# A change to a kernel

A Trainium2 kernel in Tile. Each change is traced through the code before it is run; then its result is given, and at the end why.

## The inputs

From the reference program:

~~~python
D_MODEL = 1024
BATCH = 1
SEQ = 512
DEPTH = 1
N_BRANCH = 4
D_MIX = D_MODEL // N_BRANCH
HEAD_A = 64
H_A = D_MIX // HEAD_A
LORA_W = 32
LORA_A = 32
LORA_V = 32
LORA_G = 64
LNX_EPS = 64e-5
CHUNK = 128
GROUP_B = 64
G_B = D_MIX // GROUP_B
CONV_K = 3
GROUP_D = 16
G_D = D_MIX // GROUP_D
N_STATE = 64
D_FF = 4 * D_MODEL
EPS = 1e-6
LN_EPS = 1e-5
A_COLS = 3 * D_MIX + LORA_W + LORA_A + LORA_G
B_COLS = 2 * D_MIX
C_COLS = 3 * D_MIX
D_COLS = D_MIX
GATE_COLS = N_BRANCH * D_MODEL
OFF_B = A_COLS
OFF_C = OFF_B + B_COLS
OFF_D = OFF_C + C_COLS
OFF_G = OFF_D + D_COLS
N_IN = OFF_G + GATE_COLS
DEPTH_2 = 2
HEAD_DIM = 64
N_HEADS_TOTAL = D_MODEL // HEAD_DIM
N_MEM_HEADS = 4
N_MIX_HEADS = N_HEADS_TOTAL - N_MEM_HEADS
D_MIX_2 = N_MIX_HEADS * HEAD_DIM
D_MEMQ = N_MEM_HEADS * HEAD_DIM
MEM_TOKENS = 256
D_FF_2 = 2816
CONV_WIDTH = 3
ROPE_THETA = 10000.0
Q_BLOCK = 128
DILATED_BRANCHES = ((128, 1), (512, 4), (2048, 16))
N_MIXERS = 2
N_A_LAYERS = (DEPTH_2 + 1) // 2
def setup_inputs(seed=0):
    out = dict(first_inputs(seed))
    for name, value in second_inputs(seed + 1).items():
        if name != "x":
            out[name + "_2"] = value
    return out
def setup_inputs(seed=0):
    import zlib
    import numpy as np
    out = dict(_drawn_inputs(seed))
    spreads = {}
    factors = {'rwkv_w2': 8.0,
     'rwkv_a0': 8.0,
     'rwkv_kk': 2.952,
     'rwkv_ka': 2.771,
     'rwkv_lnx_w': 5.404,
     'rwkv_lnx_b': 8.0,
     'sg_ln_w': 5.601,
     'sg_ln_b': 8.0,
     'sg_bs': 3.898,
     's5_a_re': 64.0,
     's5_a_im': 64.0,
     's5_b_re': 64.0,
     's5_b_im': 64.0,
     's5_c_re': 64.0,
     's5_c_im': 64.0,
     's5_log_dt': 64.0,
     'norm_mem_2': 4.68,
     'conv_b_2': 2.759}
    for name, (base, spread) in spreads.items():
        noise = np.random.default_rng([zlib.crc32(name.encode()), seed]).standard_normal(out[name].shape)
        drawn = base * np.exp(spread * noise) if base else spread * noise
        out[name] = __import__('jax').numpy.asarray(drawn.astype(out[name].dtype))
    for name, factor in factors.items():
        out[name] = (out[name] * factor).astype(out[name].dtype)
    return out
~~~

## The kernel

This version passes the check below. Parts that the changes do not touch are left out, as marked.

~~~python
import math
from contextlib import ExitStack, contextmanager, nullcontext
from itertools import chain
import ml_dtypes
import numpy as np
import concourse.bacc as bacc
import concourse.bass as bass
import concourse.tile as tile
from concourse import mybir
from concourse.bass_utils import run_bass_kernel_spmd
F32 = mybir.dt.float32
F32R = mybir.dt.float32r
BF16 = mybir.dt.bfloat16
I32 = mybir.dt.int32
AF = mybir.ActivationFunctionType
OP = mybir.AluOpType
AX = mybir.AxisListType
PSUM = bass.MemoryType.PSUM
DRAM = bass.MemoryType.DRAM
S = 512
D = 1024
KD = 8
EPS = 1e-6
NEG8 = -8e30
DOWN = ((8, 8, 6), (6, 6, 6, 4))
GELU_C = math.sqrt(2.0 / math.pi)
_VEC = [("ada_b", 48), ("norm_mix_g", 8), ("norm_ffn_g", 8), ("final_g", 8), ("rwkv_mu", 7),
# ... lines 28 to 30 left out
VOFF = {}
# ... lines 32 to 35 left out
NVEC = _o
A_ORDER = (6, 2, 0, 4, 3, 1, 5)
SHIFT_AT = 5
PIECES_FIRST, PIECES = 42, 1.3
def _tri(n):
    return np.triu(np.ones((n, n), np.float32))
# ... lines 42 to 74 left out
class _Core:
    WMAX = 1040
    def __init__(self, ctx, tc, dram):
        self.tc, self.nc, self.dram = tc, tc.nc, dram
        pool = lambda **kw: ctx.enter_context(tc.tile_pool(**kw))
        self.const = pool(name="const", bufs=1)
        self.small = pool(name="small", bufs=3)
        self.wpool = pool(name="w", bufs=1)
        self.tag, self.npool = {}, 0
        self.scratch = pool(name="scr", bufs=1, space=DRAM)
        self.tap = lambda name, ap: None
    @contextmanager
    def tags(self, space=None, side=None, **n):
        before = dict(self.tag)
        kw = {} if space is None else {"space": space}
        if side is not None:
            kw["side"] = side
        self.npool += 1
        with self.tc.tile_pool(name=f"p{self.npool}", bufs=1, reuse_waits="tile", **kw) as p:
            self.tag.update({t: (p, c) for t, c in n.items()})
            try:
                yield
            finally:
                self.tag = before
    def g(self, name, tag, dt=F32, shape=(128, 512)):
        p, n = self.tag[tag]
        return p.tile(list(shape), dt, name=name, tag=tag, bufs=n)
    def mm(self, name="mm"):
        return self.g(name, "mm")
    def sm(self, name="sm"):
        return self.g(name, "sm")
    def col(self, name, shape, dt=F32, bufs=3):
        return self.small.tile(list(shape), dt, name=name, tag=f"{name}", bufs=bufs)
    def vec(self, name, j=0, n=1):
        o = VOFF[name] + j
        return self.vecs[:, o:o + n]
    def wload(self, src, kt, cols, tag=None):
        nc, n = self.nc, kt * cols
        raw = self.wpool.tile([128, self.WMAX], F32, name="raw", tag="raw", bufs=4)
        if tag is None:
            hi = self.wpool.tile([128, self.WMAX], F32R, name="whi", tag="whi", bufs=3)
            lo = self.wpool.tile([128, self.WMAX], F32R, name="wlo", tag="wlo", bufs=3)
# ... lines 117 to 123 left out
    def split(self, src, tag, scale=1.0, n=512):
        nc = self.nc
        hi, lo = self.g("hi", tag, F32R), self.g("lo", tag, F32R)
        nc.scalar.activation(hi[:, :n], src, AF.Copy, scale=scale)
        if isinstance(scale, float) and scale == 1.0:
            nc.vector.tensor_tensor(lo[:, :n], src, hi[:, :n].bitcast(F32), OP.subtract)
        else:
            nc.vector.scalar_tensor_tensor(lo[:, :n], src, scale, hi[:, :n].bitcast(F32), OP.mult, OP.subtract)
        self.last = nc.cur_bb.bb.instructions[-1]
        return hi, lo
    def mm3(self, out, w, x, first=True, last=True):
        n, total = 0, 3 * len(w)
        for (wh, wl), (xh, xl) in zip(w, x):
            for a, b in ((wh, xh), (wh, xl), (wl, xh)):
                self.nc.tensor.matmul(out, lhsT=a, rhs=b, start=first and n == 0, stop=last and n == total - 1)
                n += 1
    def proj(self, src, x, kt=8, name="mm", w=None):
        wh, wl = w or self.wload(src, kt, 128)
        out = self.mm(name)
        n = x[0][0].shape[-1]
        order = list(x) if isinstance(x, dict) else range(kt)
        self.mm3(out[:, :n], [(wh[:, k], wl[:, k]) for k in order], [x[k] for k in order])
        return out[:, :n]
    def rsqrt(self, y, x, t):
        v = self.nc.vector
        v.tensor_scalar(y.bitcast(I32), x.bitcast(I32), 1, None, OP.logical_shift_right)
        v.tensor_scalar(y.bitcast(I32), y.bitcast(I32), -1.0, float(0x5F3759DF), OP.mult, OP.add)
        for _ in range(3):
            v.tensor_tensor(t, y, y, OP.mult)
            v.scalar_tensor_tensor(t, t, -0.5, x, OP.mult, OP.mult)
            v.scalar_tensor_tensor(y, t, 1.5, y, OP.add, OP.mult)
    def exp(self, out, x, pool, shape, tag):
        v = self.nc.vector
        n = pool.tile(list(shape), F32, name="ex_n", tag=tag + "n")
        ni = pool.tile(list(shape), I32, name="ex_i", tag=tag + "i")
# ... lines 159 to 169 left out
    def sincos(self, sn, cs, x, pool, shape, tag):
        v = self.nc.vector
        n = pool.tile(list(shape), F32, name="sc_n", tag=tag + "n")
        r2 = pool.tile(list(shape), F32, name="sc_r", tag=tag + "r")
# ... lines 174 to 191 left out
        for _ in range(2):
# ... lines 193 to 196 left out
    def gelu2(self, out, ps, tag, n=512):
        nc = self.nc
        x, sq = self.g("gl_x", tag), self.g("gl_s", tag)
        x, sq = x[:, :n], sq[:, :n]
        nc.scalar.copy(x, ps)
        nc.scalar.activation(sq, ps, AF.Square)
        nc.vector.tensor_scalar(sq, sq, 0.044715, 1.0, OP.mult, OP.add)
        nc.vector.tensor_tensor(sq, sq, x, OP.mult)
        nc.scalar.activation(sq, sq, AF.Tanh, scale=GELU_C)
        nc.vector.scalar_tensor_tensor(out, sq, 1.0, x, OP.add, OP.mult)
    def squares(self, xs, gain=None, tag="rm"):
        nc = self.nc
        acc = self.g("rms_a", tag)
        for k, x in enumerate(xs):
            sq = acc if k == 0 else self.g("rms_q", tag)
            nc.scalar.activation(sq, x, AF.Square, scale=1.0 if gain is None else self.vec(gain, k))
            if k:
                nc.vector.tensor_tensor(acc, acc, sq, OP.add)
        return acc
    def means(self, acc, nb=4, eps=EPS):
        nc = self.nc
        ps = self.sm("rms_p")
        for b in range(nb):
            nc.tensor.matmul(ps[:, b:b + 1], lhsT=acc[:, b * 128:(b + 1) * 128], rhs=self.ones[:, 0:1],
                             start=True, stop=True)
        v = self.col("rms_v", [128, 4])[:, 0:nb]
        nc.vector.tensor_scalar(v, ps[:, 0:nb], 1.0 / D, eps, OP.mult, OP.add)
        return v
    def factors(self, v, name):
        nb = v.shape[-1]
        y = self.small.tile([128, 4], F32, name="rms_y", tag="rms_y" + name, bufs=1)[:, 0:nb]
        self.rsqrt(y, v, self.col("rms_t", [128, 4])[:, 0:nb])
        return y
    def rms(self, xs, name):
        with self.tags(side="right", rm=2):
            y = self.factors(self.means(self.squares(xs)), name)
        return y, self.spread(y)
    def spread(self, y):
        nc, nb = self.nc, y.shape[-1]
        ps = self.sm("spr_p")
        for b in range(nb):
            nc.tensor.matmul(ps[:, b * 128:(b + 1) * 128], lhsT=y[:, b:b + 1].to_broadcast([128, 128]),
                             rhs=self.ident, start=True, stop=True)
        out = self.g("spr", "rs")
        nc.scalar.copy(out[:, 0:nb * 128], ps[:, 0:nb * 128])
        return out
    def consts(self):
        nc, d = self.nc, self.dram
        self.vecs = self.const.tile([128, NVEC], F32, name="vecs")
        nc.gpsimd.dma_start(self.vecs, d["vecs"])
        self.ones = self.const.tile([128, 2], F32, name="ones")
        nc.vector.memset(self.ones, 1.0)
    def tables(self):
        nc = self.nc
        self.ident = self._ld("k_ident", [128, 128], nc.sync)
        self.tri = self._ld("k_tri", [128, 128], nc.sync)
        self.blk = self._ld("k_blk", [128, 128], nc.sync)
        self.identb = self._ld("k_identb", [128, 128], nc.sync, dt=BF16)
        self.causal = self._ld("k_causal", [128, 128], nc.sync, dt=BF16)
    def _ld(self, name, shape, eng, pool=None, dt=F32):
        t = (pool or self.const).tile(shape, dt, name=name)
        eng.dma_start(t, self.dram[name])
        return t
def _dot(K, raw, src, row, out, scale=1.0, after=None):
    K.nc.sync.dma_start(raw, src)
    with K.tc.issue_after(after) if after is not None else nullcontext():
        K.nc.vector.tensor_tensor_reduce(raw, raw, row, scale, 0.0, OP.mult, OP.add, out)
def _ada(K, cols, tag=None, after=None):
    for j in cols:
        if tag is None:
            raw = K.wpool.tile([128, K.WMAX], F32, name="raw", tag="raw", bufs=4)[:, 0:1024]
        else:
            raw = K.g("ada_w", tag, shape=(128, 1024))
        _dot(K, raw, K.dram["ada_w"][j], K.c_row, K.modv[:, j:j + 1], 0.5, after)
        if j % 4 == 3:
            m = K.modv[:, j - 3:j + 1]
            K.nc.vector.tensor_tensor(m, m, K.vec("ada_b", j - 3, 4), OP.add)
        yield
def _row(K, col, halves):
    for q in range(2):
        ps = K.sm("row_p")
        for b in range(4):
            K.nc.tensor.matmul(ps[:, b * 128:(b + 1) * 128], lhsT=col[:, 4 * q + b:4 * q + b + 1].to_broadcast([128, 128]),
                               rhs=K.ident, start=True, stop=True)
        K.nc.scalar.copy(halves[q], ps)
def _load(K, name, rows, tag):
    tiles = []
    for k in range(rows):
        t = K.g(f"{name}{k}", tag)
        K.nc.sync.dma_start(t, K.dram[name][k])
        tiles.append(t)
    return tiles
def _start(K):
    nc, V = K.nc, K.nc.vector
    K.modv = K.const.tile([128, 48], F32, name="modv")
    K.c_row = K.g("c_row", "cr", shape=(128, D))
    c = K.g("c", "e4", shape=(128, D))
    nc.sync.dma_start(c, K.dram["c"].partition_broadcast(128))
    nc.scalar.activation(K.c_row, c, AF.Tanh, scale=0.5)
    V.scalar_tensor_tensor(K.c_row, K.c_row, 1.0, c, OP.add, OP.mult)
    g1 = K.const.tile([128, 8], F32, name="g1")
    x, K.h, K.ahead = [], [], []
    for q in range(2):
        ks = slice(4 * q, 4 * q + 4)
        for _ in _ada(K, range(8 + 4 * q, 12 + 4 * q), "e4"):
# ... lines 302 to 313 left out
    K.split_1 = K.last
# ... lines 315 to 317 left out
    K.factored = nc.cur_bb.bb.instructions[-1]
    return x, g1, K.spread(y)
def _start_shift(K, x, g1, rs):
    nc, V = K.nc, K.nc.vector
    for _ in _ada(K, range(8), "e4", K.factored):
# ... lines 323 to 331 left out
    K.last = nc.cur_bb.bb.instructions[-1]
    return h
def _memory(K):
    nc = K.nc
    mem = _load(K, "mem", 4, "mem")
    acc = K.g("mem_a", "rm")
    for j in range(4):
        sq = K.g("mem_q", "rm")
# ... lines 340 to 345 left out
    K.mem_rc = K.const.tile([128, 2], F32, name="mem_rc")
    K.mem_rs = K.const.tile([128, 256], F32, name="mem_rs")
    y = K.factors(K.means(acc, 2), "mem")
    rs = K.spread(y)
    nc.vector.tensor_copy(K.mem_rc, y)
    nc.vector.tensor_copy(K.mem_rs, rs[:, 0:256])
    K.mem_kv = {}
# ... lines 353 to 366 left out
def _mem_kv(K, l, mh):
    nc, d = K.nc, K.dram
    scr = K.scratch.tile([2, 128, 512], F32, name=f"kv_scr{l}")
# ... lines 370 to 372 left out
        ps = K.proj(d["w_mem_kv_2"][l, i], mh)
# ... lines 374 to 385 left out
    K.mem_kv[l] = scr
def _head_rsqrt(K, sq, scale, eps, guard, name):
    nc = K.nc
    pc = K.sm("hr_c")
# ... lines 390 to 405 left out
def _wkv(K, i, la, r2, k2, v2, ya):
    nc, V, A, T = K.nc, K.nc.vector, K.nc.scalar, K.nc.tensor
    c3 = lambda t: t.rearrange("p (n c) -> p n c", n=8)
    ci = slice(i * 128, (i + 1) * 128)
    def heads(name, src):
        hl = K.split(src, "rw")
        yield
        ps = K.sm(name)
        for j in range(2):
            T.matmul(ps, lhsT=K.blkr, rhs=hl[j], start=j == 0, stop=j == 1)
        return ps
    ps = K.sm("z")
    T.matmul(ps, lhsT=K.lora[0:96, 0, ci], rhs=la[0][0:96], start=True, stop=True)
    ld = K.g("ld", "rw")
    A.activation(ld, ps, AF.Tanh, bias=K.w0h[:, i:i + 1], scale=0.5)
    V.tensor_scalar(ld, ld, 1.0, -0.5 * math.exp(-0.5), OP.add, OP.mult)
    ps = K.sm("z")
    T.matmul(ps, lhsT=K.lora[0:96, 1, ci], rhs=la[1][0:96], start=True, stop=True)
    a = K.g("a", "rw")
    A.activation(a, ps, AF.Tanh, bias=K.a0h[:, i:i + 1], scale=0.5)
    V.tensor_scalar(a, a, 0.5, 0.5, OP.mult, OP.add)
    ps = K.sm("z")
    T.matmul(ps, lhsT=K.lora[:, 2, ci], rhs=la[2], start=True, stop=False)
    for r in range(2):
        T.matmul(ps, lhsT=K.lora[96:128, r, ci], rhs=la[r][96:128], start=False, stop=r == 1)
# ... lines 431 to 433 left out
    L = K.g("L", "rw")
# ... lines 435 to 444 left out
    A.activation(em, Lm, AF.Exp, scale=-1.0)
    V.tensor_tensor(e0, Lm, ld, OP.subtract)
    A.activation(e0, e0, AF.Exp)
    kk, sq = K.g("kk", "rw"), K.g("sq", "rw")
# ... lines 449 to 459 left out
    ps = yield from heads("bon", bt)
# ... lines 461 to 474 left out
    H = [slice(0, 64), slice(64, 128)]
    m3 = lambda j, n: K.masks[:, j:j + 1].to_broadcast([128, n, 64])
    def tokens(src, dst):
        ps = K.sm("tok")
        for q in range(4):
            T.transpose(ps[:, q * 128:(q + 1) * 128], src(q), K.ident)
        p4 = ps.rearrange("p (q h c) -> p q h c", q=4, h=2)
        for z in range(2):
            for h in range(2):
                A.copy(dst[H[h], z::2], p4[H[z], :, h])
    vt, kt = c3(K.g("vt", "rw")), c3(K.g("kt", "rw"))
# ... lines 486 to 509 left out
    ps = K.sm("a")
# ... lines 511 to 523 left out
        ps = K.sm("pu")
# ... lines 525 to 546 left out
    ps = K.sm("akv")
# ... lines 548 to 554 left out
        ps = K.sm("pq")
# ... lines 556 to 565 left out
        ps = K.sm("pbr")
# ... lines 567 to 578 left out
        ps = K.sm("st")
# ... lines 580 to 602 left out
    ps = yield from heads("om", o)
    V.scalar_tensor_tensor(oc, ps, -1.0 / 64, o, OP.mult, OP.add)
    yield
    sq = K.g("sq", "rw")
# ... lines 607 to 614 left out
def _wkv_consts(K, pool, la):
    nc = K.nc
    K.w0h = pool.tile([128, 4], F32, name="w0h")
    nc.vector.tensor_scalar(K.w0h, K.vec("rwkv_w0", 0, 4), 0.5, None, OP.mult)
    K.a0h = K.w0h[:, 2:4]
    K.ka1 = pool.tile([128, 2], F32, name="ka1")
    nc.vector.tensor_scalar(K.ka1, K.vec("rwkv_ka", 0, 2), -1.0, 1.0, OP.mult, OP.add)
    K.blkr = pool.tile([128, 128], F32R, name="blkr")
# ... lines 623 to 625 left out
    K.lora = pool.tile([128, 3, 256], F32R, name="lora_s")
# ... lines 627 to 630 left out
    st = [K.g("la_s0", "rk", F32R)] + [pool.tile([128, S], F32R, name=f"la_s{j}") for j in (1, 2)]
# ... lines 632 to 639 left out
    K.masks = masks.rearrange("p (m c) -> p m c", m=9)
    K.eye64 = pool.tile([128, 64], F32, name="eye64")
    nc.vector.tensor_copy(K.eye64[0:64], K.ident[0:64, 0:64])
    nc.vector.tensor_copy(K.eye64[64:128], K.ident[64:128, 64:128])
    K.seg = pool.tile([128, S], F32, name="seg")
# ... lines 645 to 647 left out
def _rwkv(K, x, g1, rs):
    nc, d = K.nc, K.dram
    tiles = []
    for i, j in enumerate(A_ORDER):
        ps = K.proj(d["w_in"][j], K.h, w=K.ahead.pop(0) if K.ahead else None)
        p = K.g("rp", "rk")
        nc.scalar.copy(p, ps)
        tiles.append(p)
        if i == SHIFT_AT:
            h = _start_shift(K, x, g1, rs)
    K.h = h
    return tiles
def _rwkv_shift(K, ps, rs):
    nc, d, V = K.nc, K.dram, K.nc.vector
    row = [K.g("sh_row", "yd") for _ in range(2)]
    _row(K, K.modv, row)
    part = K.const.tile([128, 2, 7], F32, name="rk_sp")
# ... lines 665 to 669 left out
    mu, mu1 = K.vec("rwkv_mu", 0, 7), K.const.tile([128, 7], F32, name="mu1")
    V.tensor_scalar(mu1, mu, -1.0, 1.0, OP.mult, OP.add)
    sv = K.const.tile([128, 2, 7], F32, name="rk_sv")
# ... lines 673 to 678 left out
        nc.scalar.activation(out, p, AF.Identity, bias=sv[:, 0, j:j + 1], scale=mu1[:, j:j + 1])
# ... lines 680 to 688 left out
    return la, [tiles[1:4], tiles[4:7]]
def _merge(K, b, outs, acc, ada, halves=None):
    nc, d = K.nc, K.dram
    name = ("rwkv_out", "sg_out", "conv_out", "s5_glu_w")[b]
# ... lines 693 to 700 left out
        for _ in range(1 if first else 2):
# ... lines 702 to 708 left out
        nc.scalar.activation(th, gp, AF.Tanh, scale=0.5)
# ... lines 710 to 746 left out
def _sg_branch(K, after):
    nc, d = K.nc, K.dram
    with K.tc.tile_pool(name="sgp", bufs=1, side="right") as sp:
        lnw = sp.tile([128, 2, 256], F32, name="sg_ln")
        bs = sp.tile([128, 2, 128], F32, name="sg_bs")
# ... lines 752 to 787 left out
        K.sg_normed = nc.cur_bb.bb.instructions[-1]
# ... lines 789 to 804 left out
    return out
def _cmul(V, ore, oim, are, aim, bre, bim, t, conj=False):
    add, sub = (OP.add, OP.subtract) if conj else (OP.subtract, OP.add)
    V.tensor_tensor(ore, are, bre, OP.mult)
    V.tensor_tensor(t, aim, bim, OP.mult)
    V.tensor_tensor(ore, ore, t, add)
    V.tensor_tensor(oim, aim, bre, OP.mult)
    V.tensor_tensor(t, are, bim, OP.mult)
    V.tensor_tensor(oim, oim, t, OP.subtract if conj else OP.add)
def _s5_setup(K, sp):
    nc, d, V = K.nc, K.dram, K.nc.vector
# ... lines 816 to 821 left out
    t8 = lambda n: sp.tile([128, 8], F32, name=n)
# ... lines 823 to 830 left out
    pw = sp.tile([128, 2, 8, 9], F32, name="s5_pw")
    t = sp.tile([128, 8, 8], F32, name="s5_t")
# ... lines 833 to 856 left out
    bb = sp.tile([128, 2, 8, 16], F32, name="s5_bb")
    tb = sp.tile([128, 8, 16], F32, name="s5_tb")
    ex = lambda z: z.unsqueeze(2).to_broadcast([128, 8, 16])
    _cmul(V, bb[:, 0], bb[:, 1], b4[:, 0], b4[:, 1], ex(q), ex(qi), tb)
    return dict(pr=pr, pi=pi, bb=bb, c4=c4, mag=mag, sn=sn, cs=cs, s=s)
def _s5_tables(K, sp, z):
    nc, V = K.nc, K.nc.vector
    pr, pi, bb, c4, mag, sn, cs, s = (z[n] for n in ("pr", "pi", "bb", "c4", "mag", "sn", "cs", "s"))
    t8 = lambda n: sp.tile([128, 8], F32, name=n)
    Q = [K.g(f"s5_Q{x}", "e4", shape=(128, 8, 128)) for x in range(2)]
# ... lines 867 to 869 left out
    w = [128, 8, 8, 16]
    pk = lambda z, o: z[:, :, o:o + 8].unsqueeze(3).to_broadcast(w)
    mk = lambda z: z.unsqueeze(2).to_broadcast(w)
    _cmul(V, v4(Q[0]), v4(Q[1]), pk(pr, 0), pk(pi, 0), mk(bb[:, 0]), mk(bb[:, 1]), v4(tq))
    _cmul(V, v4(W2[0]), v4(W2[1]), pk(pr, 1), pk(pi, 1), mk(c4[:, 0]), mk(c4[:, 1]), v4(tq))
    V.tensor_scalar(W2[1], W2[1], -1.0, None, OP.mult)
    cb = K.g("s5_cb", "e", shape=(128, 2, 8, 32))
    nc.gpsimd.memset(cb, 0.0)
    for h in range(2):
        hs = slice(h * 64, (h + 1) * 64)
        V.tensor_copy(cb[hs, 0, :, h * 16:(h + 1) * 16], c4[hs, 0])
        V.tensor_scalar(cb[hs, 1, :, h * 16:(h + 1) * 16], c4[hs, 1], -1.0, None, OP.mult)
    QT = [K.g(f"s5_QT{x}", "e4", shape=(128, 8, 128)) for x in range(2)]
    for x in range(2):
        for q4 in range(2):
            ps = K.sm("s5q")
            for p in range(4):
                nc.tensor.transpose(ps[:, p * 128:(p + 1) * 128], Q[x][:, 4 * q4 + p], K.ident)
            nc.scalar.copy(QT[x][:, 4 * q4:4 * q4 + 4].rearrange("p a b -> p (a b)"), ps)
    ps = K.sm("s5k")
    for p in range(8):
        for x in range(2):
            nc.tensor.matmul(ps[:, p * 32:(p + 1) * 32], lhsT=Q[x][:, p], rhs=cb[:, x, p], start=x == 0, stop=x == 1)
    kt = sp.tile([128, 256], F32, name="s5_kt")
    nc.scalar.copy(kt, ps[:, 0:256])
    scr = K.scratch.tile([128, 256], F32, name="s5_scr")
    nc.gpsimd.dma_start(scr, kt)
    ti = [K.g(f"s5_ti{x}", "e4", shape=(128, 4, 256)) for x in range(2)]
    toe = [K.g(f"s5_toe{x}", "e4", shape=(128, 8, 128)) for x in range(2)]
    for x in range(2):
        nc.gpsimd.memset(ti[x], 0.0)
        for j in range(4 * x + 4):
            i0, o = max(j - 4 * x, 0), (7 - j) * 16
            nc.gpsimd.dma_start(ti[x][o:o + 16, i0:4],
                                scr.rearrange("(k c) f -> c k f", c=16)[:, 4 * x + i0 - j:4 * x + 4 - j])
        for y in range(2):
# ... lines 906 to 908 left out
    for _ in range(3):
# ... lines 910 to 915 left out
    tp = sp.tile([128, 8, 32], F32, name="s5_tp")
# ... lines 917 to 921 left out
    while n < 63:
        m = min(n, 63 - n)
        last = lambda z: ph[z][:, :, n:n + 1].to_broadcast([128, 8, m])
        _cmul(V, ph[0][:, :, n + 1:n + m + 1], ph[1][:, :, n + 1:n + m + 1], ph[0][:, :, 1:m + 1],
              ph[1][:, :, 1:m + 1], last(0), last(1), tp[:, :, 0:m])
        n += m
    rr = K.g("s5_rr", "e", shape=(128, 8, 64))
    V.tensor_copy(rr, mag.unsqueeze(2).to_broadcast([128, 8, 64]))
    V.memset(rr[:, :, 0:1], 0.0)
    return dict(W2=W2, toe=toe, QT=QT, ph=ph, rr=rr)
def _s5_branch(K, tab):
    nc, d, V, T = K.nc, K.dram, K.nc.vector, K.nc.tensor
    ud = []
    for i in range(2):
        u = K.g(f"s5u{i}", "e")
        nc.scalar.copy(u, K.proj(d["w_in"][17 + i], K.h))
        ud.append(u)
    ut = [K.g(f"s5_ut{i}", "e4", shape=(128, 8, 8, 16)) for i in range(2)]
    for i in range(2):
        for q in range(2):
            ps = K.sm("s5b")
            for jj in range(4):
                T.transpose(ps[0:64, jj * 128:(jj + 1) * 128], ud[i][:, 4 * q + jj:S:8], K.ident)
            for jj in range(4):
                j = 4 * q + jj
                nc.scalar.copy(ut[i][0:64, :, 7 - j],
                               ps[0:64, jj * 128:(jj + 1) * 128].rearrange("p (g c) -> p g c", g=8))
    ub = K.g("s5_ub", "e4", shape=(128, 16, 64))
    for q in range(2):
        ps = K.sm("s5c")
        for g in range(8):
            T.transpose(ps[:, g * 64:(g + 1) * 64], ut[q][0:64, g].rearrange("p k c -> p (k c)"),
                        K.ident[0:64, 0:64])
        nc.scalar.copy(ub[:, 8 * q:8 * q + 8].rearrange("p g n -> p (g n)"), ps)
    bps = []
    for x in range(2):
        ps = K.sm("s5w")
        for p in range(8):
            for h in range(2):
                T.matmul(ps[h * 64:(h + 1) * 64, p * 64:(p + 1) * 64], lhsT=tab["QT"][x][:, p, h * 64:(h + 1) * 64],
                         rhs=ub[:, 2 * p + h], start=True, stop=True)
        b = K.g(f"s5_b{x}", "e", shape=(128, 8, 64))
        nc.scalar.copy(b.rearrange("p g n -> p (g n)"), ps)
        bps.append(b)
    ph = tab["ph"]
    z = [K.g(f"s5_z{x}", "e", shape=(128, 8, 64)) for x in range(2)]
    t = K.g("s5_tz", "yd", shape=(128, 8, 64))
    _cmul(V, z[0], z[1], bps[0], bps[1], ph[0], ph[1], t, conj=True)
    f = lambda q: q.rearrange("p g n -> p (g n)")
    for x in range(2):
# ... lines 972 to 974 left out
    for x in range(2):
        nc.gpsimd.memset(xb[x], 0.0)
        for h in range(2):
            hs = slice(h * 64, (h + 1) * 64)
            V.tensor_copy(xb[x][hs, :, h, 1:64], z[x][hs, :, 0:63])
    yb = K.g("s5_yb", "e4", shape=(128, 16, 64))
    for q in range(2):
        ps = K.sm("s5y")
        for p in range(4):
            pp = 4 * q + p
            o = ps[:, p * 128:(p + 1) * 128]
            for x in range(2):
                T.matmul(o, lhsT=tab["W2"][x][:, pp], rhs=xb[x][:, pp].rearrange("p a n -> p (a n)"), start=x == 0,
                         stop=False)
            for h in range(2):
                T.matmul(o[:, h * 64:(h + 1) * 64], lhsT=tab["toe"][q][:, 2 * p + h], rhs=ub[:, 2 * pp + h], start=False,
                         stop=h == 1)
        nc.scalar.copy(yb[:, 8 * q:8 * q + 8].rearrange("p g n -> p (g n)"), ps)
    yt = [K.g(f"s5_yt{i}", "e4", shape=(128, 8, 8, 16)) for i in range(2)]
    for q in range(4):
        ps = K.sm("s5d")
        for g in range(4):
            T.transpose(ps[0:64, g * 128:(g + 1) * 128], yb[:, 4 * q + g], K.ident)
        nc.scalar.copy(yt[q // 2][0:64, :, 4 * (q % 2):4 * (q % 2) + 4].rearrange("p i g c -> p g i c"),
                       ps[0:64].rearrange("p (g i c) -> p g i c", g=4, i=8))
    out = []
    for i in range(2):
        ps = K.sm("s5e")
        for j in range(8):
            T.transpose(ps[:, j:S:8], yt[i][0:64, j].rearrange("p g c -> p (g c)"), K.ident[0:64, 0:64])
        y = K.g("s5yy", "e")
        V.scalar_tensor_tensor(y, ud[i], K.vec("s5_d", i), ps, OP.mult, OP.add)
        K.tap(f"yd{i}", y)
        g2 = K.g("s5g", "e")
# ... lines 1009 to 1011 left out
def _first_block(K):
    nc, d = K.nc, K.dram
    with ExitStack() as mix:
        tags = lambda **n: mix.enter_context(K.tags(**n))
        tags(h=16, y=8, yd=4, rk=8, cr=1)
        tags(space=PSUM, mm=3, sm=5)
        tags(side="right", tm=2)
        ada = _ada(K, range(16, 48))
        with K.tags(e=9, e4=8):
            with K.tc.tile_pool(name="s5", bufs=1) as sp:
                x, g1, rs = _start(K)
                tiles = _rwkv(K, x, g1, rs)
                last = K.last
                with K.tc.issue_after(K.split_1):
                    z = _s5_setup(K, sp)
                yc = _conv_branch(K)
                yb = _sg_branch(K, last)
                acc = [K.g(f"acc{m}", "xr") for m in range(8)]
                for _ in _merge(K, 2, yc, acc, ada):
                    pass
                la, pairs = _rwkv_shift(K, tiles, rs)
                with K.tc.issue_after(last):
                    tab = _s5_tables(K, sp, z)
            yd = _s5_branch(K, tab)
        with K.tags(rw=16, rw4=4), K.tc.tile_pool(name="rwc", bufs=1) as cp:
            la = _wkv_consts(K, cp, la)
            ya, mg = [], []
            fill = chain(_merge(K, 1, yb, acc, ada), _merge(K, 3, yd, acc, ada), ada)
            for _ in range(PIECES_FIRST):
                next(fill, None)
# ... lines 1042 to 1045 left out
        for _ in fill:
            pass
        tags(mg=16)
        for _ in _merge(K, 0, ya, acc, ada, mg):
            pass
        for m in range(8):
            K.tap(f"acc{m}", acc[m])
        K.xr = _load(K, "x", 8, "xr")
        for m in range(8):
# ... lines 1055 to 1057 left out
def _feed_forward(K):
    nc, d, V = K.nc, K.dram, K.nc.vector
    mem = _memory(K)
    mh = _mem_halves(K, 1, mem, "o")
    _, rs = K.rms(K.xr, "ff")
    g2 = K.const.tile([128, 8], F32, name="g2c")
    V.scalar_tensor_tensor(g2, K.modv[:, 32:40], 1.0, K.vec("norm_ffn_g", 0, 8), OP.add, OP.mult)
    h = []
    for k in range(KD):
        hf, sh = K.g("hf2", "t"), K.modv[:, 24 + k:25 + k]
        V.scalar_tensor_tensor(hf, K.xr[k], g2[:, k:k + 1], rs, OP.mult, OP.mult)
        hi, lo = K.g("hi", "x", F32R), K.g("lo", "x", F32R)
        nc.scalar.activation(hi, hf, AF.Identity, bias=sh)
        V.scalar_tensor_tensor(lo, hf, sh, hi.bitcast(F32), OP.add, OP.subtract)
        h.append((hi, lo))
# ... lines 1073 to 1087 left out
    gg = K.const.tile([128, 8], F32, name="gg")
    V.tensor_tensor(gg, K.vec("final_g", 0, 8), K.vec("norm_mix_2", 0, 8), OP.mult)
    x = [K.split(K.xr[k], "x", gg[:, k:k + 1]) for k in range(KD)]
    s1, s2 = K.squares(K.xr), K.squares(K.xr, "final_g")
    m1, m2 = K.means(s1), K.means(s2, eps=0.0)
    r1 = K.factors(m1, "f1")
    t = K.col("rms_t", [128, 4])
    V.tensor_tensor(t, r1, r1, OP.mult)
    V.tensor_tensor(m2, m2, t, OP.mult)
    V.tensor_scalar(m2, m2, EPS, None, OP.add)
    r2 = K.factors(m2, "f2")
    V.tensor_tensor(r2, r2, r1, OP.mult)
    rs2, rs1 = K.spread(r2), K.spread(r1)
    _mem_kv(K, 0, mh)
    for m in range(8):
        V.scalar_tensor_tensor(K.xr[m], K.xr[m], K.vec("final_g", m), rs1, OP.mult, OP.mult)
        K.tap(f"x1_{m}", K.xr[m])
    return x, r2, rs2
H = (slice(0, 64), slice(64, 128))
def _stack_q(K, q):
    nc, out = K.nc, []
    for h in range(2):
        s = K.g("sq", "st", F32R)
        nc.scalar.activation(s[H[h]], q[H[h]], AF.Copy)
        nc.vector.tensor_tensor(s[H[1 - h]], q[H[h]], s[H[h]].bitcast(F32), OP.subtract)
        out.append(s)
    return out
def _stack_k(K, k, n=512):
    nc = K.nc
    his, los = [], []
    for h in range(2):
        hi, lo = K.g("skh", "st", F32R), K.g("skl", "st", F32R)
        for x in (h, 1 - h):
            nc.scalar.activation(hi[H[x], :n], k[H[h]], AF.Copy)
        for x in (h, 1 - h):
            nc.vector.tensor_tensor(lo[H[x], :n], k[H[h]], hi[H[h], :n].bitcast(F32), OP.subtract)
        his.append(hi)
        los.append(lo)
    return his, los
def _attend(K, q, k, nk, vals, add=None, diag=None):
    nc, T, V, A = K.nc, K.nc.tensor, K.nc.vector, K.nc.scalar
    po = K.g("po", "po")
    kh, kl = k
    pts = []
    for half in range(2):
# ... lines 1133 to 1135 left out
        for h in range(2):
            for qb in range(2 * half, 2 * half + 2):
# ... lines 1138 to 1140 left out
                c = slice(qb * 128, (qb + 1) * 128)
                T.matmul(ps[:, 0:w], lhsT=q[h][:, c], rhs=kh[h][:, 0:w], start=True, stop=False)
                T.matmul(ps[:, 0:w], lhsT=q[h][:, c], rhs=kl[h][:, 0:w], start=False, stop=diag is None)
                if diag is not None:
                    T.matmul(ps[:, n - 128:n], lhsT=K.identb, rhs=diag, start=False, stop=True)
                p = K.g("p", "p")
                nm, l = K.col("at_m", [128, 1], bufs=4), K.col("at_l", [128, 1], bufs=4)
                if add is not None:
                    V.tensor_tensor_reduce(p[:, 0:n], ps[:, 0:n], add(h, qb, n), -0.125, 3.0e38, OP.add, OP.min, nm)
                    A.activation(p[:, 0:n], p[:, 0:n], AF.Exp, bias=nm, scale=-1.0, accum_out=l)
                else:
                    V.tensor_reduce(nm, ps[:, 0:n], AX.X, OP.max)
                    V.tensor_scalar(nm, nm, -0.125, None, OP.mult)
                    A.activation(p[:, 0:n], ps[:, 0:n], AF.Exp, bias=nm, scale=0.125, accum_out=l)
                V.reciprocal(l, l)
                if (qb + h) % 2:
                    V.tensor_scalar(p[:, 0:n], p[:, 0:n], l, None, OP.mult)
                else:
                    A.activation(p[:, 0:n], p[:, 0:n], AF.Copy, scale=l)
                pp = K.g("pT", "pT")
                for b in range(n // 128):
                    T.transpose(pp[:, b * 128:(b + 1) * 128], p[:, b * 128:(b + 1) * 128], K.ident)
                src, dst = pp[:, 0:n].rearrange("p (b x) -> p b x", x=128), pt[:, h, 0:n // 128, qb % 2]
                if (qb + h) % 2:
                    A.copy(dst, src)
                else:
                    V.tensor_copy(dst, src)
    last = None
    for half in (1, 0):
        pt, nkb = pts[half]
        for b in range(nkb):
            q0 = max(b - 2 * half, 0) if nk is None else 0
            for h in (1, 0):
                with K.tc.issue_after(last) if last is not None else nullcontext():
                    T.matmul(po[H[h], (2 * half + q0) * 128:(2 * half + 2) * 128], lhsT=vals(b, h),
                             rhs=pt[:, h, b, q0:2], start=b == 0, stop=b == nkb - 1)
                last = nc.cur_bb.bb.instructions[-1]
    return po
def _values(K, x, src, widths, rs):
# ... lines 1180 to 1182 left out
    for ch, w in enumerate(widths):
        for b in range(4):
            if b == 0:
                wl = [K.wload(src[ch, kc], 4, w) for kc in range(2)]
            ps = K.mm("vt")
            K.mm3(ps[:, 0:w], [tuple(t[:, b * 128:(b + 1) * 128] for t in x[k]) for k in range(8)],
                  [(wl[k // 4][0][:, k % 4], wl[k // 4][1][:, k % 4]) for k in range(8)])
            nc.scalar.activation(out[:, b, c:c + w], ps[:, 0:w], AF.Copy, scale=rs[:, b:b + 1])
        c += w
    return out
def _forget(K, v):
    nc, V = K.nc, K.nc.vector
    with K.tc.tile_pool(name="fg", bufs=1) as fp:
        sh = [128, 4, 12]
        t = lambda n: fp.tile(sh, F32, name=n)
        bf = fp.tile([128, 12], F32, name="bf")
        nc.gpsimd.dma_start(bf, K.dram["b_forget_2"].partition_broadcast(128))
        z, x, e, s, p, lf = (t("fg_" + n) for n in ("z", "x", "e", "s", "p", "l"))
        V.tensor_tensor(z, v[:, :, 768:780], bf.unsqueeze(1).to_broadcast(sh), OP.add)
        V.tensor_scalar(x, z, -1.0, None, OP.mult)
        V.tensor_tensor(x, x, z, OP.min)
        K.exp(e, x, fp, sh, "fge")
        V.tensor_scalar(s, e, 2.0, None, OP.add)
        V.reciprocal(s, s)
        V.tensor_tensor(s, s, e, OP.mult)
        V.tensor_tensor(x, s, s, OP.mult)
# ... lines 1209 to 1214 left out
        ps = K.sm("fgc")
        for b in range(4):
            nc.tensor.matmul(ps[0:12, b * 128:(b + 1) * 128], lhsT=lf[:, b], rhs=K.tri, start=True, stop=b == 0)
            for a in range(b):
                nc.tensor.matmul(ps[0:12, b * 128:(b + 1) * 128], lhsT=lf[:, a],
                                 rhs=K.ones[:, 0:1].to_broadcast([128, 128]), start=False, stop=a == b - 1)
        c = fp.tile([12, S], F32, name="fg_c")
        nc.scalar.activation(c, ps[0:12], AF.Copy, scale=-8.0)
        scr = K.scratch.tile([12, S], F32, name="fg_scr")
        nc.gpsimd.dma_start(scr, c)
    def pair(i):
        cn = [K.g("cn", "cn") for _ in range(2)]
        for h in range(2):
            nc.gpsimd.dma_start(cn[h], scr[2 * i + h].partition_broadcast(128))
        return cn
    return pair
def _mix(K, l, x, rc, rs):
    nc, d, V, A = K.nc, K.dram, K.nc.vector, K.nc.scalar
    src = d["w_in_dil_2" if l else "w_in_fox_2"]
    def feature_tile(j, rope=False):
        ps = K.proj(src[j], x)
        t = K.g("qk", "t")
        if not rope:
            V.tensor_tensor(t, ps, rs, OP.mult)
            return t
        sw = K.g("sw", "t")
        for o in (0, 64):
            A.copy(sw[o:o + 32], ps[o + 32:o + 64])
            A.copy(sw[o + 32:o + 64], ps[o:o + 32])
        V.tensor_tensor(t, ps, cos, OP.mult)
        V.tensor_tensor(sw, sw, sin, OP.mult)
        V.tensor_tensor(t, t, sw, OP.add)
        return t
    outs = {}
    mk, mv = K.g("mk", "mkv", shape=(128, 2, 256)), K.g("mv", "mkv", shape=(128, 2, 256))
    nc.scalar.dma_start(mk.rearrange("p a b -> p (a b)"), K.mem_kv[l][0])
    nc.scalar.dma_start(mv.rearrange("p a b -> p (a b)"), K.mem_kv[l][1])
    v = _values(K, x, d["w_dil_v_2" if l else "w_fox_v_2"], (256,) * 3 if l else (260,) * 3, rc)
    if l == 0:
        forget = _forget(K, v)
        diag = K.causal
    else:
        dil = K.g("dil", "dil", shape=(128, 1280))
        nc.gpsimd.dma_start(dil, d["k_dil"])
        cos, sin = K.g("cos", "cn"), K.g("sin", "cn")
        nc.gpsimd.dma_start(cos, d["k_cos"])
        nc.gpsimd.dma_start(sin, d["k_sin"])
        V.tensor_tensor(cos, cos, rs, OP.mult)
        V.tensor_tensor(sin, sin, rs, OP.mult)
    for i in range(2):
        q = feature_tile(12 + i)
        sk = _stack_k(K, mk[:, i], 256)
        po = _attend(K, _stack_q(K, q), sk, 256, lambda b, h: mv[:, b, (2 * i + h) * 64:(2 * i + h + 1) * 64])
        outs[6 + i] = K.split(po, "ao")
    for i in range(6):
        q, k = feature_tile(i, l == 1), feature_tile(6 + i, l == 1)
        vals = lambda b, h: v[:, b, (2 * i + h) * 64:(2 * i + h + 1) * 64]
        if l == 0:
            cn = forget(i)
            po = _attend(K, _stack_q(K, q), _stack_k(K, k), None, vals, lambda h, qb, n: cn[h][:, 0:n], diag)
        else:
            off = lambda qb: 64 * qb * (qb + 1)
            po = _attend(K, _stack_q(K, q), _stack_k(K, k), None, vals, lambda h, qb, n: dil[:, off(qb):off(qb) + n])
        outs[i] = K.split(po, "ao")
    for m in range(8):
        ps = K.proj(d["w_out_2"][l, m], outs)
        V.tensor_tensor(K.xr[m], K.xr[m], ps, OP.add)
        K.tap(f"xm{l}_{m}", K.xr[m])
def _finish(K, out, f, w):
    nc, V = K.nc, K.nc.vector
    n, nb = 256, 2
    def scale(q, rs, m):
        c = slice(q * n, q * n + n)
        r = K.g("fin_y", "t").rearrange("p (m c) -> p m c", m=2)
        for i in range(2):
            V.tensor_tensor(r[:, i], K.xr[m + i][:, c], rs[:, 0:n], OP.mult)
        nc.sync.dma_start(out[m:m + 2, :, c].rearrange("m p c -> p m c"), r)
    rs = None
    for q in range(2):
        c = slice(q * n, q * n + n)
        with K.tags(side="right", rm=2):
            acc = K.g("fin_a", "rm")[:, 0:n]
            for m in range(8):
                ps = K.mm("fin")[:, 0:n]
                K.mm3(ps, [(w[m][0][:, k], w[m][1][:, k]) for k in range(len(f))], [(h[:, c], e[:, c]) for h, e in f])
                x = K.xr[m][:, c]
                V.tensor_tensor(x, x, ps, OP.add)
                K.tap(f"xf1_{m}_{q}", x)
                sq = acc if m == 0 else K.g("fin_q", "rm")[:, 0:n]
                nc.scalar.activation(sq, x, AF.Square)
                if m:
                    V.tensor_tensor(acc, acc, sq, OP.add)
                nc.scalar.activation(x, x, AF.Copy, scale=K.vec("norm_final_2", m))
                if q and 3 <= m < 7:
                    scale(0, rs, 2 * (m - 3))
            y = K.factors(K.means(acc, nb), f"fin{q}")
        rs = K.sm("fin_r")
        for b in range(nb):
            nc.tensor.matmul(rs[:, b * 128:(b + 1) * 128], lhsT=y[:, b:b + 1].to_broadcast([128, 128]), rhs=K.ident,
                             start=True, stop=True)
    for m in range(0, 8, 2):
        scale(1, rs, m)
def _conv_ffn(K, l, x, rs, out):
    nc, d, V, A = K.nc, K.dram, K.nc.vector, K.nc.scalar
    def conv(j):
        ps = K.proj(d["w_up_2"][l, j], x)
        u, c = K.g("u", "t"), K.g("cv", "t")
        tap = lambda t: K.vec("conv_w_2", (l * 3 + t) * 44 + j)
        V.tensor_tensor(u, ps, rs, OP.mult)
        A.activation(c, u, AF.Identity, bias=K.vec("conv_b_2", l * 44 + j), scale=tap(2))
        V.scalar_tensor_tensor(c[:, 1:], u[:, 0:S - 1], tap(1), c[:, 1:], OP.mult, OP.add)
        V.scalar_tensor_tensor(c[:, 2:], u[:, 0:S - 2], tap(0), c[:, 2:], OP.mult, OP.add)
        return c
    def ups(j0, kt):
        f = []
        for j in range(j0, j0 + kt):
            val, gt = conv(j), conv(22 + j)
            th = K.g("cth", "t")
            A.activation(th, gt, AF.Tanh, scale=0.5)
            V.scalar_tensor_tensor(th, th, 1.0, gt, OP.add, OP.mult)
            V.tensor_tensor(th, th, val, OP.mult)
            f.append(K.split(th, "o", 0.5))
        return f
    def down(j0, f):
        for m in range(8):
            ps = K.proj(d[f"w_down_2_{l}_{j0}"][m], f, len(f))
            V.tensor_tensor(K.xr[m], K.xr[m], ps, OP.add)
    starts = [sum(DOWN[l][:i]) for i in range(len(DOWN[l]))]
    late = None
    for i, (j0, kt) in enumerate(zip(starts, DOWN[l])):
        f = ups(j0, kt)
        if l == 1 and i == len(starts) - 2:
            late = j0, f
        elif l == 1 and i == len(starts) - 1:
            down(*late)
            w = d[f"w_down_2_{l}_{j0}"]
            halves = [K.wload(w[m], kt, 128, "x") for m in range(8)]
            _finish(K, out, f, halves)
        else:
            down(j0, f)
    if l == 0:
        for m in range(8):
            K.tap(f"xf{l}_{m}", K.xr[m])
def _layer(K, l, out, normed=None):
    if normed is not None:
        x, rc, rs = normed
    else:
        x = [K.split(K.xr[k], "x", K.vec("norm_mix_2", 8 * l + k)) for k in range(KD)]
        rc, rs = K.rms(K.xr, f"m{l}")
    with K.tags(ao=16, p=3, pt2=2, pt4=1, cn=2 if l else 4, v=1, mkv=2, st=8, **({"dil": 1} if l else {})):
        _mix(K, l, x, rc, rs)
    x = [K.split(K.xr[k], "x", K.vec("norm_ffn_2", 8 * l + k)) for k in range(KD)]
    _, rs = K.rms(K.xr, f"f{l}")
    with K.tags(o=24):
        _conv_ffn(K, l, x, rs, out)
def emit(tc, dram, out, tap=None, upto=9):
    with ExitStack() as ctx:
        K = _Core(ctx, tc, dram)
        ctx.enter_context(K.tags(rs=2))
        if tap is not None:
            K.tap = tap
        K.consts()
        ctx.enter_context(K.tags(side="right", xr=8))
        _first_block(K)
        with K.tags(space=PSUM, mm=3, sm=2, pT=2, po=1), K.tags(x=16, t=4):
            with K.tags(o=24), K.tags(side="right", mem=4, mkv=2, rm=4):
                normed = _feed_forward(K)
            if upto > 1:
                _layer(K, 0, out, normed)
            if upto > 2:
                _layer(K, 1, out)
def _slabs(w, kt, cols):
    k, n = w.shape
    a = w.reshape(kt, 128, n // cols, cols).transpose(2, 1, 0, 3)
    return np.ascontiguousarray(a).reshape(n // cols, 128, kt * cols)
def _halves(w, cols):
    k, n = w.shape
    a = w.reshape(2, 4, 128, n // cols, cols).transpose(3, 0, 2, 1, 4)
    return np.ascontiguousarray(a).reshape(n // cols, 2, 128, 4 * cols)
def _columns(v):
    return np.asarray(v).reshape(-1, 128).T
def _arrays(a):
# ... lines 1397 to 1435 left out
    r["b_forget_2"] = np.ascontiguousarray(a["b_forget_2"][0])
    vec = {n: a[n] for n, _ in _VEC}
    r["vecs"] = np.concatenate([_columns(vec[n]) for n, _ in _VEC], 1)
    return {k: np.ascontiguousarray(v) for k, v in r.items()}
def kernel(**inputs):
    arrays = _arrays(inputs)
    nc = bacc.Bacc("TRN2", target_bir_lowering=False, num_devices=1)
    dram = {n: nc.dram_tensor(n, v.shape, mybir.dt.from_np(v.dtype), kind="ExternalInput").ap()
            for n, v in arrays.items()}
    out = nc.dram_tensor("out", (8, 128, S), F32, kind="ExternalOutput").ap()
    with tile.TileContext(nc) as tc:
        emit(tc, dram, out)
    r = run_bass_kernel_spmd(nc, [arrays], core_ids=[0])
    return np.ascontiguousarray(r.results[0]["out"].reshape(D, S).T).reshape(1, S, D)
~~~

## The check

Each version is built for the chip and then run in the instruction-level simulator with its race detector on. The run must end, and the outputs must be finite and agree with the reference within bounds. A version can fail by a data race, a semaphore race, a deadlock, NaN or inf, wrong values, a read of memory that it has not written, or a refusal by the build. The simulator fills memory that was never written with NaN and refuses most reads of bytes that still belong to an earlier tile. Tile gives a tile its slot at its first write; tiles of one tag take their slots in the order in which the code first writes them, while other ready work may be reordered; a deadlock over slots is found when the kernel is built. The race detector takes semaphore waits and drains, with what follows from them, as order. Queue order serves between TensorE's matmuls and transposes, except in the row-tile case below; on another engine it does not order a compute instruction's write after an earlier compute instruction's read, whatever the distance. It also counts as data races, when nothing orders them, two engines on one PSUM bank and 32-partition quadrant, reads included; two matmuls from different row tiles of one tiling mode into one bank and quadrant; and two Pool instructions in which different Q7 cores both read or both write the same 16 partitions, the cores being counted from each operand's start partition. A wait on an engine's compute instruction covers its earlier compute instructions. Most reads of SBUF or PSUM bytes last written under another tensor's name are refused, padding included.

## Change 1, to the kernel above

~~~diff
--- before.py
+++ after.py
@@ -1281,19 +1281,33 @@
         V.tensor_tensor(K.xr[m], K.xr[m], ps, OP.add)
         K.tap(f"xm{l}_{m}", K.xr[m])
 def _finish(K, out, f, w):
-    nc, V = K.nc, K.nc.vector
+    nc, V, A, T = K.nc, K.nc.vector, K.nc.scalar, K.nc.tensor
     n, nb = 256, 2
-    def scale(q, rs, m):
+    eps = K.ones[:, 1:2]
+    V.memset(eps, EPS)
+    def scale(q, rs, m, own=False):
         c = slice(q * n, q * n + n)
         r = K.g("fin_y", "t").rearrange("p (m c) -> p m c", m=2)
         for i in range(2):
-            V.tensor_tensor(r[:, i], K.xr[m + i][:, c], rs[:, 0:n], OP.mult)
-        nc.sync.dma_start(out[m:m + 2, :, c].rearrange("m p c -> p m c"), r)
+            (nc.gpsimd if own else V).tensor_tensor(r[:, i], K.xr[m + i][:, c], rs[:, 0:n], OP.mult)
+        (A if own else nc.sync).dma_start(out[m:m + 2, :, c].rearrange("m p c -> p m c"), r)
+    def factors(sums, name):
+        v, t = (K.col(f"rms_{a}", [128, 4])[:, 0:nb] for a in "vt")
+        y = K.small.tile([128, 4], F32, name="rms_y", tag="rms_y" + name, bufs=1)[:, 0:nb]
+        for b in range(nb):
+            A.activation(y[:, b:b + 1], sums[b][:, 0:1], AF.Sqrt, bias=eps, scale=1.0 / D)
+            V.tensor_scalar(v[:, b:b + 1], sums[b][:, 0:1], 1.0 / D, EPS, OP.mult, OP.add)
+        V.reciprocal(y, y)
+        V.tensor_tensor(t, y, y, OP.mult)
+        V.scalar_tensor_tensor(t, t, -0.5, v, OP.mult, OP.mult)
+        V.scalar_tensor_tensor(y, t, 1.5, y, OP.add, OP.mult)
+        return y
     rs = None
     for q in range(2):
         c = slice(q * n, q * n + n)
-        with K.tags(side="right", rm=2):
+        with K.tags(side="right", rm=3):
             acc = K.g("fin_a", "rm")[:, 0:n]
+            sums = [K.g("rms_p", "pT") for _ in range(nb)]
             for m in range(8):
                 ps = K.mm("fin")[:, 0:n]
                 K.mm3(ps, [(w[m][0][:, k], w[m][1][:, k]) for k in range(len(f))], [(h[:, c], e[:, c]) for h, e in f])
@@ -1301,18 +1315,25 @@
                 V.tensor_tensor(x, x, ps, OP.add)
                 K.tap(f"xf1_{m}_{q}", x)
                 sq = acc if m == 0 else K.g("fin_q", "rm")[:, 0:n]
-                nc.scalar.activation(sq, x, AF.Square)
-                if m:
+                A.activation(sq, x, AF.Square)
+                if 0 < m < 7:
                     V.tensor_tensor(acc, acc, sq, OP.add)
-                nc.scalar.activation(x, x, AF.Copy, scale=K.vec("norm_final_2", m))
+                if m >= 6:
+                    for b in range(nb):
+                        T.matmul(sums[b][:, 0:1], lhsT=(acc if m == 6 else sq)[:, b * 128:(b + 1) * 128],
+                                 rhs=K.ones[:, 0:1], start=m == 6, stop=m == 7)
+                A.activation(x, x, AF.Copy, scale=K.vec("norm_final_2", m))
                 if q and 3 <= m < 7:
                     scale(0, rs, 2 * (m - 3))
-            y = K.factors(K.means(acc, nb), f"fin{q}")
+            y = factors(sums, f"fin{q}")
         rs = K.sm("fin_r")
         for b in range(nb):
-            nc.tensor.matmul(rs[:, b * 128:(b + 1) * 128], lhsT=y[:, b:b + 1].to_broadcast([128, 128]), rhs=K.ident,
-                             start=True, stop=True)
-    for m in range(0, 8, 2):
+            T.matmul(rs[:, b * 128:(b + 1) * 128], lhsT=y[:, b:b + 1].to_broadcast([128, 128]), rhs=K.ident,
+                     start=True, stop=True)
+    own = K.g("fin_s", "t")
+    A.copy(own[:, 0:n], rs[:, 0:n])
+    scale(1, own, 6, own=True)
+    for m in range(0, 6, 2):
         scale(1, rs, m)
 def _conv_ffn(K, l, x, rs, out):
     nc, d, V, A = K.nc, K.dram, K.nc.vector, K.nc.scalar
~~~

### Trace

1. Hunks in order.
 - Head of `_finish`: aliases `A`, `T`; `eps = K.ones[:, 1:2]` is overwritten by `V.memset(eps, EPS)`. Buffer: const tile `ones` [128,2].
 - `scale`: an `own` flag moves the two multiplies to Pool and the store to the ACT queue. Buffers: `fin_y` (tag t), `K.xr`, `out`.
 - New local `factors`: ACT Sqrt and a Vector affine read `sums[b]`, then reciprocal and one Newton step. Tags `rms_v`, `rms_t`, `rms_yfin{q}`.
 - `rm=2` becomes `rm=3`; `sums` is two tiles of PSUM tag `pT`.
 - Loop: adds stop at m=6; matmuls into `sums` at m=6 and m=7; `K.means` is gone, and with it one `sm` tile per q.
 - Tail: `own` (tag t) is a copy of `rs`; m=6 is scaled on Pool first, then m=0,2,4 on Vector.

2. Does overwriting column 1 of `ones` damage another reader? The printed readers, `means` and `_forget`, use `K.ones[:, 0:1]`. Any hidden reader sits earlier in the program, since `_finish` is the last call of layer 1's feed-forward. Tile orders the memset after such reads by its access history. The column was already written by `nc.vector.memset(self.ones, 1.0)`, and `eps` is the same tensor under the same name. The Sqrt readers come after the memset in code, so they get 1e-6. Column 0, the matmul operand, stays 1.0.

3. Is the sum complete? Run q=0, n=256. At m=0, `sq = acc`, and Square writes acc. At m=1 `fin_q` is slot 2, with acc+=sq1. At m=2 it is slot 3. At m=3 it returns to slot 2, which is free after the m=1 add. At m=6, `0 < m < 7` holds, so acc contains squares 0..6; only then do the matmuls read acc[:,0:128] and acc[:,128:256] with `start=True, stop=False`. At m=7 no add is made; sq7 goes in with `start=False, stop=True`. Total = 7+1 squares. Each is squared before `A.activation(x, x, AF.Copy, ...)` rescales x, and Tile keeps that write behind the Square's read. The sum is right.

4. Do the accumulation groups disturb each other? `sums[0]` and `sums[1]` are separate [128,512] fp32 tiles, 2 KiB each, one bank each. The PSUM skill page says that a start clears the bits of the whole bank over the written quadrants; here nothing else shares the bank. Between m=6 and m=7 the `mm` products go to the `mm` banks. The second matmul has the same column 0 and all 128 partitions, so it adds. Only `[:, 0:1]` is read, which is written. Closed.

5. PSUM slots: mm 3 + sm 2 + pT 2 + po 1 = 8 banks, unchanged. Could `pT` deadlock? Last attention tiles are finished before, being evacuated into `pt`. q=0 takes both slots at m=6; the readers in `factors` depend on m=7 only. q=1's `sums` are first written at q=1, m=6, and wait for those readers. The q=0 factors do not depend on any q=1 write, so no cycle. `tile()` being called before m=0 takes no slot. `sm`: fin_r of q=0 and fin_r of q=1, two tiles over two slots. Fine.

6. Could ACT and Vector collide on a `sums[b]` bank? `A.activation(y[:, b:b+1], sums[b][:, 0:1], AF.Sqrt...)` and `V.tensor_scalar(v..., sums[b]...)` are two reads of one bank with no data edge. The chip would raise a collision for read against read. Tile tracks by bank and serialises any two engines on one bank within a tensor, reads included. Both reads go through the same tile, so they are ordered. The same rule closes `A.copy(own[:, 0:n], rs[:, 0:n])` against the Vector reads of `rs` for m=0,2,4. While q=0's `sums[1]` is being written and `sums[0]` read, the banks differ.

7. Arithmetic of `factors`. y=sqrt(S/1024+1e-6) per column b; both columns 0,1 are written before `V.reciprocal(y, y)` over [128,2]. v=S/1024+1e-6 in both columns. t=y², then t=-0.5·y²·v, y=(t+1.5)·y: the Newton step for 1/sqrt(v). The ScalarE skill page warns that sqrt may be off by a 65536-ULP budget, about 0.8% at worst; one step leaves about 1.5·e² = 1e-4 at that extreme, and the measured 58 ULP leaves nothing. Sqrt needs another table set; the page says a load is placed before each activation that needs one. Operands: PSUM in, SBUF out, [128,1] SBUF bias, float scale; legal. In-place y uses are elementwise.

8. Tags in `small`: `rms_v` and `rms_t` keep [128,4] and three bufs; `rms_yfin0`/`rms_yfin1` are the same tags and sizes that `K.factors` made. The generator over "vt" yields v then t. Unwritten columns 2,3 are never read, since every slice is 0:nb. The spread then reads `y[:, b:b+1]` for b=0,1. Closed.

9. Pool operands: `r[:, i]`, `K.xr[6..7][:, 256:512]` and `own[:, 0:256]`, all SBUF. Does Pool meet PSUM? With `own=True` the `rs` argument is the copied SBUF tile, so no. All start at partition 0, so every Q7 core touches its own 16 partitions; the two multiplies write disjoint halves of r. The parameter `own` inside `scale` shadows nothing harmful, since `rs` carries the tile. The DMA on ACT is HWDGE without cast, and it waits for Pool under Tile.

10. Tag t has four slots. First writes in code order: q=0 fin_y at m=3,4,5,6 (four), `own`, fin_y for m=6, then fin_y for 0,2,4. `own` waits for the first q=0 store to finish; its fin_y waits for the second; the next two take the third and fourth; the last takes `own`'s slot after Pool's reads. Pool needs only `own` and its own fin_y. Nothing waits on a later tile. Columns 256:512 of `own` are neither written nor read.

11. Output coverage for q=1: own writes out[6:8], the loop 0,2,4 writes out[0:6]; q=0 covers 2·(3..6−3)=0,2,4,6. All rows are written once and the regions are disjoint. xr[6], xr[7] were scaled by `norm_final_2` in the loop, and Tile orders Pool behind ACT.

12. Space: rm grows by one [128,512] fp32 tile, 2048 B. Named at this point: w 41,600, rs 4,096, xr 16,384, x 32,768, t 8,192, o 49,152, rm 6,144: 158,336 B. The const and small pools are partly left out, yet their printed tiles are a few KiB against about 212,992 usable. The pool closes after its matmuls are traced, with reuse waits by tile. `_arrays` and `wload` are partly left out, but neither is altered.

13. Weighing: no fault was followed to a failure. The riskiest new access is the pair of ACT and Vector reads of `sums[b]` in one bank; both name the same tile, `sums = [K.g("rms_p", "pT") ...]`, so Tile's bank tracking orders them. Smaller residual doubt lies with the Sqrt table and unseen space. The forecast is that the version passes.

Verdict before the run: it passes the check (chance of passing: 89 in 100).

### Result

The version passed the check. It also gave the right result on a Trainium2 chip.

## Why change 1 passed

A near version was refused by the build:

~~~text
ValueError: Not enough space for pool "sgp" with 5 kb per partition, max_allocated=0 in MemoryType.SB. There was 4.90625 kb per partition left
  Pool allocated at kernel.py:749
  line 1466, in kernel: emit(tc, dram, out)
  line 1390, in emit: with ExitStack() as ctx:
~~~

From that version to this one:

~~~diff
--- before.py
+++ after.py
@@ -1284,5 +1284,5 @@
     nc, V, A, T = K.nc, K.nc.vector, K.nc.scalar, K.nc.tensor
     n, nb = 256, 2
-    eps = K.col("fin_e", [128, 1], bufs=1)
+    eps = K.ones[:, 1:2]
     V.memset(eps, EPS)
     def scale(q, rs, m, own=False):
@@ -1292,8 +1292,10 @@
             (nc.gpsimd if own else V).tensor_tensor(r[:, i], K.xr[m + i][:, c], rs[:, 0:n], OP.mult)
         (A if own else nc.sync).dma_start(out[m:m + 2, :, c].rearrange("m p c -> p m c"), r)
-    def factors(ps):
-        v, y, t = (K.col(f"fin_{a}", [128, nb]) for a in "vyt")
-        A.activation(y, ps[:, 0:nb], AF.Sqrt, bias=eps, scale=1.0 / D)
-        V.tensor_scalar(v, ps[:, 0:nb], 1.0 / D, EPS, OP.mult, OP.add)
+    def factors(sums, name):
+        v, t = (K.col(f"rms_{a}", [128, 4])[:, 0:nb] for a in "vt")
+        y = K.small.tile([128, 4], F32, name="rms_y", tag="rms_y" + name, bufs=1)[:, 0:nb]
+        for b in range(nb):
+            A.activation(y[:, b:b + 1], sums[b][:, 0:1], AF.Sqrt, bias=eps, scale=1.0 / D)
+            V.tensor_scalar(v[:, b:b + 1], sums[b][:, 0:1], 1.0 / D, EPS, OP.mult, OP.add)
         V.reciprocal(y, y)
         V.tensor_tensor(t, y, y, OP.mult)
@@ -1306,5 +1308,5 @@
         with K.tags(side="right", rm=3):
             acc = K.g("fin_a", "rm")[:, 0:n]
-            sums = K.sm("rms_p")
+            sums = [K.g("rms_p", "pT") for _ in range(nb)]
             for m in range(8):
                 ps = K.mm("fin")[:, 0:n]
@@ -1319,10 +1321,10 @@
                 if m >= 6:
                     for b in range(nb):
-                        T.matmul(sums[:, b:b + 1], lhsT=(acc if m == 6 else sq)[:, b * 128:(b + 1) * 128],
+                        T.matmul(sums[b][:, 0:1], lhsT=(acc if m == 6 else sq)[:, b * 128:(b + 1) * 128],
                                  rhs=K.ones[:, 0:1], start=m == 6, stop=m == 7)
                 A.activation(x, x, AF.Copy, scale=K.vec("norm_final_2", m))
                 if q and 3 <= m < 7:
                     scale(0, rs, 2 * (m - 3))
-            y = factors(sums)
+            y = factors(sums, f"fin{q}")
         rs = K.sm("fin_r")
         for b in range(nb):
~~~

The easiest place to break lies far from `_finish`. `self.small` stays open for the whole kernel, so each tag first used in `_finish` is charged against the first block too, where `_sg_branch` opens `sgp`.

The near version shows it: `sgp` wanted 5 KiB (5120 B) and found 4.90625 (5024 B), 96 B short. `eps = K.col("fin_e", ...)` took one slot and `K.col(f"fin_{a}", [128, nb])` nine. At 32 B of padding each that is 320 B, less two `rms_yfin` slots dropped (64 B): 256 B net.

This version adds nothing to `small`. It reuses `rms_v`, `rms_t` and `"rms_y" + name` with the names, shapes and buffer counts of the old calls, and puts `eps` in column 1 of `ones`, which no other printed line reads. The message names `sgp`, not `small`; that a pool's tags all count while it is open follows from the pair, since the lines that differ all lie in `_finish` and in SBUF change only the tags of `small` and the place of `eps`. The padding comes from the library's rules.

A second risk was also removed. The near version held both sums in one tile, `sums[:, b:b + 1]`. By the PSUM skill page the second `start` clears the bank's bits, so column 0 at m=7 would overwrite its partial sum (not run). `K.g("rms_p", "pT")` per b gives each group its own bank.

The trace in hindsight. The forecast was right. Steps 4 and 8 decided it: separate `pT` banks for the two groups, and tags that match those of `K.factors`.

Recounted: 8 banks in step 5, 158,336 B in step 12, squares 0..6 plus square 7 in step 3.

Step 12 summed only the point where `_finish` runs. A tight point is `sgp` in the first block, to which `small` also counts, so step 8's match of tags and sizes is what answers the space question, though the trace did not connect the two. Step 12 left the `const` and `small` totals open; the result settles that they fit. Step 2 had answered the unseen readers of `ones` by order: they come before `_finish`, and the memset waits for them; the pass agrees.

To carry over. When a late helper gains tags in a pool that is open for the whole kernel, add their padded slots at the kernel's tightest allocation, not only where the helper runs. When two accumulation groups that each begin with a `start` are open at once on the same 32-partition quadrants, check that each has its own PSUM bank.
